# A change to a kernel

A Trainium2 kernel in Tile. Each change is traced through the code before it is run; then its result is given, and at the end why.

## The inputs

From the reference program:

~~~python
D_MODEL = 2048
BATCH = 1
SEQ = 256
DEPTH = 1
N_MEM = 256
D_MIX = 2 * D_MODEL
D_SSD = D_MIX // 2
D_SC = D_MIX - D_SSD
SSD_HEADDIM = 64
SSD_HEADS = D_SSD // SSD_HEADDIM
SSD_GROUPS = 4
SSD_STATE = 128
SSD_CONV = 4
SSD_CHUNK = 256
D_XBC = D_SSD + 2 * SSD_GROUPS * SSD_STATE
DT_MIN = 1e-3
DT_MAX = 1e-1
SC_CONV = 3
SC_GROUPS = 16
XA_HEADS = 4
XA_HEADDIM = 128
D_XA = XA_HEADS * XA_HEADDIM
D_FF = ((8 * D_MODEL + 3 * 256 - 1) // (3 * 256)) * 256
NORM_EPS = 1e-5
D_IN_PROJ = D_SSD + D_XBC + SSD_HEADS + 3 * D_SC
IN_SPLITS = [D_SSD,
             D_SSD + D_XBC,
             D_SSD + D_XBC + SSD_HEADS,
             D_SSD + D_XBC + SSD_HEADS + D_SC,
             D_SSD + D_XBC + SSD_HEADS + 2 * D_SC]
kernel_name = "hybrid_ssd_shortconv_memxattn_trunk"
~~~

The reference program's inputs, by name, type and shape:

~~~text
x: float32 [1, 256, 2048]
mem: float32 [1, 256, 2048]
norm_mix: float32 [1, 2048]
w_in: float32 [1, 2048, 11296]
ssd_conv_w: float32 [1, 4, 3072]
ssd_conv_b: float32 [1, 3072]
dt_bias: float32 [1, 32]
a_log: float32 [1, 32]
d_skip: float32 [1, 32]
ssd_norm: float32 [1, 2048]
sc_conv_w: float32 [1, 3, 2048]
sc_norm: float32 [1, 2048]
w_out: float32 [1, 4096, 2048]
mem_norm: float32 [2048]
norm_xa: float32 [1, 2048]
w_q: float32 [1, 2048, 512]
w_k: float32 [1, 2048, 512]
w_v: float32 [1, 2048, 512]
w_o: float32 [1, 512, 2048]
norm_ffn: float32 [1, 2048]
w_gate: float32 [1, 2048, 5632]
w_up: float32 [1, 2048, 5632]
w_down: float32 [1, 5632, 2048]
norm_final: float32 [2048]
~~~

## The kernel

This version passes the check below. Parts that the changes do not touch are left out, as marked.

~~~python
import concourse.bass as bass
import concourse.tile as tile
from concourse import mybir
F32 = mybir.dt.float32
F32R = mybir.dt.float32r
AF = mybir.ActivationFunctionType
ALU = mybir.AluOpType
PSUM = bass.MemoryType.PSUM
DRAM = bass.MemoryType.DRAM
T = 256
D = 2048
KT = D // 128
FF = 5632
FT = FF // 128
H = 32
EPS = 1e-5
NEG = -3.0e38
XSCALE = 128.0 ** -0.5
_W = [("nmem", 16), ("nmix", 16), ("nxa", 16), ("nffn", 16), ("nfin", 16),
      ("nssd", 16), ("nsc", 16), ("cw", 96), ("cb", 24), ("sw", 48),
      ("dsk", 16), ("dtb", 32), ("alog", 32)]
VOFF, _o = {}, 0
for _n, _k in _W:
    VOFF[_n] = _o
    _o += _k
NV = _o
ZT, XT, BT, CT = 0, 16, 32, 36
UT, SBT, SCT = 0, 16, 32
def stream_plan():
    p = []
    p += [(("k0",), 512), (("v0",), 512)]
    for kt in range(1, KT):
        p.append((("kv", kt), 1024))
    for g in range(4):
        for t in [BT + g, CT + g] + [ZT + 4 * g + j for j in range(4)] + [XT + 4 * g + j for j in range(4)]:
            p += [(("a", t, c), 1024) for c in range(2)]
    for j in range(16):
        for t in (SCT + j, UT + j, SBT + j):
            p += [(("b", t, c), 1024) for c in range(2)]
    for t, c in [(0, 0), (1, 0), (2, 0), (0, 1), (1, 1), (2, 1)] + [(t, c) for t in range(3, 16) for c in range(2)]:
        p += [(("wo", t, 2 * c), 1024), (("wo", t, 2 * c + 1), 1024)]
    for t, c in [(0, 0), (1, 0), (0, 1), (1, 1), (2, 0), (2, 1), (3, 0), (3, 1)]:
        p.append((("q", t, c), 1024))
    for c in range(8):
        p.append((("o", c), 1024))
    for m, t, c in [("g", 0, 0), ("u", 0, 0), ("g", 1, 0), ("u", 1, 0),
                    ("g", 0, 1), ("u", 0, 1), ("g", 1, 1), ("u", 1, 1)]:
        p.append(((m, t, c), 1024))
    for t in range(2, FT):
        for m in "gu":
            p += [((m, t, c), 1024) for c in range(2)]
    for t, c in down_order():
        p.append((("d", t, c), 512 if c == 5 else 1024))
    return p
def down_order():
    o = [(0, 0), (0, 1), (1, 0), (1, 1), (0, 2), (0, 3), (0, 4), (0, 5),
         (1, 2), (1, 3), (1, 4), (1, 5)]
    for t in range(2, 16):
        o += [(t, c) for c in range(6)]
    return o
def trunk(tc, wst, vecs, xp, mp, wdt_in, outp):
    nc = tc.nc
    plan = stream_plan()
    index = {k: i for i, (k, _) in enumerate(plan)}
    offs, o = [], 0
    for _, w in plan:
        offs.append(o)
        o += 128 * w
    from contextlib import ExitStack
    with ExitStack() as ctx:
        E = ctx.enter_context
        cp = E(tc.tile_pool(name="const", bufs=1))
        rawp = E(tc.tile_pool(name="raw", bufs=6))
        hip = E(tc.tile_pool(name="hi", bufs=4))
        lop = E(tc.tile_pool(name="lo", bufs=4))
        sp = E(tc.tile_pool(name="slots", bufs=68))
        tp = E(tc.tile_pool(name="tmp", bufs=8))
        accp = E(tc.tile_pool(name="acc", bufs=4, space=PSUM))
        mscp = E(tc.tile_pool(name="msc", bufs=4, space=PSUM))
        drp = E(tc.tile_pool(name="scr", bufs=1, space=DRAM))
        E(tc.manual_schedule(engines={mybir.EngineType.PE, mybir.EngineType.SP}))
        cnt = [0]
        def nm(s):
            cnt[0] += 1
            return f"{s}{cnt[0]}"
        def slot(shape=(128, 512), dt=F32):
            return sp.tile(list(shape), dt, tag="s", name=nm("s"))
        def tmp(shape=(128, T)):
            return tp.tile(list(shape), F32, tag="t", name=nm("t"))
        def acc():
            return accp.tile([128, 512], F32, tag="a", name=nm("a"))
        def msc():
            return mscp.tile([128, 512], F32, tag="m", name=nm("m"))
        mm = nc.tensor.matmul
        act = nc.scalar.activation
        tt = nc.vector.tensor_tensor
        ts = nc.vector.tensor_scalar
        stt = nc.vector.scalar_tensor_tensor
        gtt = nc.gpsimd.tensor_tensor
        raws, his, los = {}, {}, {}
        nload, nsplit = [0], [0]
        before = {}
        def load_to(n):
            while nload[0] < min(n, len(plan)):
                i = nload[0]
                w = plan[i][1]
                for f in before.pop(i, ()):
                    f()
                r = rawp.tile([128, 1024], F32, tag="r", name=nm("r"))
                nc.sync.dma_start(r[:, :w], wst[offs[i]:offs[i] + 128 * w].rearrange("(p n) -> p n", p=128))
                raws[i] = r
                nload[0] += 1
        def split_to(n):
            while nsplit[0] < min(n, len(plan)):
                i = nsplit[0]
                key, w = plan[i]
                r = raws.pop(i)
                h = hip.tile([128, 1024], F32R, tag="h", name=nm("h"))
                l = lop.tile([128, 1024], F32R, tag="l", name=nm("l"))
                n = 2 if key[0] in ("q", "o") else 1
                for j in range(n):
                    c = slice(j * w // n, (j + 1) * w // n)
                    (nc.any.tensor_copy if i > 1 else nc.scalar.copy)(h[:, c], r[:, c])
                    tt(l[:, c], r[:, c], h[:, c].bitcast(F32), ALU.subtract)
                los[i] = l
                his[i] = h
                nsplit[0] += 1
        vec = cp.tile([128, NV], F32, name="vec")
        def v(name, i):
            return vec[:, VOFF[name] + i:VOFF[name] + i + 1]
        def hilo_scaled(src, gain):
            a = slot(dt=F32R)
            act(a[:, 0:T], src, AF.Identity, scale=gain)
            stt(a[:, T:], src, gain, a[:, 0:T].bitcast(F32), ALU.mult, ALU.subtract)
            return a
        def hilo(src, engine=nc.vector):
            a = slot(dt=F32R)
            nc.scalar.copy(a[:, 0:T], src)
            engine.tensor_tensor(a[:, T:], src, a[:, 0:T].bitcast(F32), op=ALU.subtract)
            return a
        def evac_sum(ps, dst):
            t = tmp()
            nc.scalar.copy(t, ps[:, T:])
            tt(dst, ps[:, 0:T], t, ALU.add)
        def flip(src):
            ps = msc()
            for i, a in enumerate(src):
                for tb in range(2):
                    nc.tensor.transpose(ps[:, i * T + tb * 128:i * T + tb * 128 + 128],
                                        a[:, tb * 128:tb * 128 + 128], ident)
            return ps
        def small(name):
            return cp.tile([128, 2], F32, tag=name, name=nm(name), bufs=4)
        def feature_sums(src):
            ps = flip(src)
            e = small("rv")
            n = len(src)
            with tc.high_priority():
                if n == 1:
                    nc.vector.tensor_reduce(e, ps[:, 0:T].rearrange("p (b f) -> p b f", b=2),
                                            axis=mybir.AxisListType.X, op=ALU.add)
                else:
                    nc.vector.tensor_reduce(e, ps[:, 0:n * T].rearrange("p (i b f) -> p b i f", i=n, b=2),
                                            axis=mybir.AxisListType.XY, op=ALU.add)
            return e
        def feature_squares(src):
            ps = flip([src])
            e = small("rv")
            j = tmp()
            for tb in range(2):
                act(j[:, tb * 128:tb * 128 + 128], ps[:, tb * 128:tb * 128 + 128], AF.Square,
                    accum_out=e[:, tb:tb + 1])
            return e
        def inv_rms(e, n):
            r = small("rr")
            with tc.high_priority():
                ts(e, e, 1.0 / n, EPS, ALU.mult, ALU.add)
                gtt(r, e, half, op=ALU.pow)
            return r
        def bcast(r):
            ps = msc()
            for tb in range(2):
                nc.tensor.transpose(ps[:, tb * 128:tb * 128 + 128],
                                    r[:, tb:tb + 1].to_broadcast([128, 128]), ident)
            return ps
        now = [0]
        procs = []
        ready = {}
        def step():
            alive = []
            cur = list(procs)
            procs.clear()
            for p in cur:
                try:
                    next(p)
                    alive.append(p)
                except StopIteration:
                    pass
            procs[:0] = alive
        def done(k):
            ready[k] = now[0]
        def is_ready(k):
            return ready.get(k, 1 << 30) < now[0]
        AHEAD = 6
        def unit(parts, post=None):
            first = [index[k] for k in parts[0][0]]
            last = max([index[k] for ks, _ in parts for k in ks])
            load_to(last + AHEAD - 1)
            split_to(last + 1)
            for i, (ks, fn) in enumerate(parts):
                fn()
                if i == 0:
                    step()
                    split_to(last + 3)
            load_to(last + AHEAD)
            if post is not None:
                procs.append(post)
            now[0] += 1
        def fin(key):
            i = index[key]
            return his[i], los.get(i)
        def mm_tile(ps, key, acts, k0, start, stop, fold=False):
            h, l = fin(key)
            n = plan[index[key]][1] // 128
            for k in range(n):
                a = acts[k0 + k]
                if fold:
                    w = h[:, k * 128:k * 128 + 128]
                    mm(ps[:, 0:T], w, a[:, 0:T], start=start and k == 0, stop=False)
                    mm(ps[:, 0:T], w, a[:, T:], start=False, stop=False)
                    mm(ps[:, 0:T], l[:, k * 128:k * 128 + 128], a[:, 0:T], start=False, stop=stop and k == n - 1)
                    continue
                mm(ps, h[:, k * 128:k * 128 + 128], a, start=start and k == 0, stop=False)
                mm(ps[:, 0:T], l[:, k * 128:k * 128 + 128], a[:, 0:T], start=False, stop=stop and k == n - 1)
        U = cp.tile([128, T], F32, name="U")
        ident = cp.tile([128, 128], F32, name="ident")
        half = cp.tile([128, 2], F32, name="half")
        c0 = VOFF["nmem"] + 16
        wdt = slot()
        mraw, xraw = {}, {}
        def load_pair(src, dst, i):
            t = slot()
            nc.sync.dma_start(t, src[i])
            dst[i] = t
        nc.gpsimd.memset(half, -0.5)
        act(small("rv"), half, AF.Identity)
        nc.sync.dma_start(vec[:, 0:c0], vecs[:, 0:c0])
        mraw[0] = slot()
        nc.sync.dma_start(mraw[0][:, 0:T], mp[0][:, 0:T])
        before[1] = [lambda: nc.sync.dma_start(mraw[0][:, T:], mp[0][:, T:])]
        before[4] = [lambda: nc.sync.dma_start(vec[:, c0:], vecs[:, c0:])]
        for p in range(1, 8):
            before.setdefault(2 * p + 1, []).append(lambda p=p: load_pair(mp, mraw, p))
        for p in range(8):
            before.setdefault(p + 4, []).append(lambda p=p: load_pair(xp, xraw, p))
        before.setdefault(13, []).append(lambda: nc.sync.dma_start(wdt, wdt_in))
        load_to(4)
        nc.gpsimd.memset(U, 1.0)
        nc.gpsimd.affine_select(out=ident, in_=U[:, 128:], pattern=[[1, 128]], compare_op=ALU.is_equal,
                                fill=0.0, base=0, channel_multiplier=-1)
        nc.gpsimd.affine_select(out=U[:, 0:128], in_=U[:, 0:128], pattern=[[1, 128]], compare_op=ALU.is_ge,
                                fill=0.0, base=0, channel_multiplier=-1)
        warm = msc()
        for _ in range(4):
            mm(warm[:, 0:T], U[:, 128:], U, start=True, stop=True)
        mh = {}
        def prep_mem(kt):
            mh[kt] = hilo_scaled(mraw[kt // 2][:, (kt % 2) * T:(kt % 2) * T + T], v("nmem", kt))
        kacc = [acc() for _ in range(4)]
        vacc = [msc() for _ in range(2)]
        xn = {}
        def sumsq_add(state, sq):
            if state:
                gtt(state[0], state[0], sq, op=ALU.add)
            else:
                state.append(sq)
        def x_norm():
            st = []
            for i in range(8):
                while i not in xraw:
                    yield
                sq = slot()
                act(sq, xraw[i], AF.Square)
                sumsq_add(st, sq)
                yield
            r = inv_rms(feature_sums([st[0][:, 0:T], st[0][:, T:]]), D)
            yield
            yield
            rb = bcast(r)
            rbs = slot()
            with tc.high_priority():
                nc.scalar.copy(rbs[:, 0:T], rb[:, 0:T])
            for kt in range(KT):
                x = xraw[kt // 2][:, (kt % 2) * T:(kt % 2) * T + T]
                stt(x, x, v("nmix", kt), rbs[:, 0:T], ALU.mult, ALU.mult)
                a = slot(dt=F32R)
                nc.scalar.copy(a[:, 0:T], x)
                gtt(a[:, T:], x, a[:, 0:T].bitcast(F32), op=ALU.subtract)
                xn[kt] = a
                if now[0] < 15:
                    yield
        def mem_stats():
            st = []
            for i in range(8):
                sq = slot()
                act(sq, mraw[i], AF.Square)
                sumsq_add(st, sq)
                yield
            yield
            r = inv_rms(feature_sums([st[0][:, 0:T], st[0][:, T:]]), D)
            yield
            yield
            rb = bcast(r)
            yield
            for p in range(2):
                for i in range(2):
                    k = KTs[p][:, i * T:i * T + T]
                    tt(k, k, rb[:, 0:T], ALU.mult)
                yield
            for mb in range(2):
                ts(Vs[mb], Vs[mb], r[:, mb:mb + 1], None, ALU.mult)
        procs.append(x_norm())
        def kv_unit(kt):
            def part_k(key):
                h, l = fin(key)
                a = mh[kt]
                s, e = kt == 0, kt == KT - 1
                for t in range(4):
                    mm(kacc[t], h[:, t * 128:t * 128 + 128], a, start=s, stop=False)
                    mm(kacc[t][:, 0:T], l[:, t * 128:t * 128 + 128], a[:, 0:T], start=False, stop=e)
            def part_v(key, o):
                h, l = fin(key)
                a = mh[kt]
                s, e = kt == 0, kt == KT - 1
                for mb in range(2):
                    ah, al = a[:, mb * 128:mb * 128 + 128], a[:, T + mb * 128:T + mb * 128 + 128]
                    mm(vacc[mb], ah, h[:, o:o + 512], start=s, stop=False)
                    mm(vacc[mb], ah, l[:, o:o + 512], start=False, stop=False)
                    mm(vacc[mb], al, h[:, o:o + 512], start=False, stop=e)
            def loads():
                if kt + 2 < KT:
                    prep_mem(kt + 2)
            if kt == 0:
                unit([([("k0",)], lambda: (part_k(("k0",)), loads())), ([("v0",)], lambda: part_v(("v0",), 0))])
            else:
                key = ("kv", kt)
                unit([([key], lambda: (part_k(key), part_v(key, 512), loads()))])
        with tc.manual_schedule(engines={mybir.EngineType.Activation, mybir.EngineType.DVE}):
            prep_mem(0)
            split_to(1)
            split_to(2)
            prep_mem(1)
        for kt in range(KT):
            kv_unit(kt)
        KTs, Vs = [], []
        def kv_post():
            for p in range(2):
                kk = slot()
                for i in range(2):
                    evac_sum(kacc[2 * p + i], kk[:, i * T:i * T + T])
                KTs.append(kk)
            for mb in range(2):
                vv = slot()
                nc.scalar.copy(vv, vacc[mb])
                Vs.append(vv)
            for _ in range(12):
                yield
            yield from mem_stats()
        procs.append(kv_post())
        dtn = cp.tile([128, 2, H], F32, name="dtn")
        acs = cp.tile([128, 2, H], F32, name="acs")
        scr = drp.tile([H, 384], F32, name="acsT")
        def dt_proc():
            ps = msc()
            for kt in range(KT):
                c = kt % 4
                mm(ps[32 * c:32 * c + 32, 0:T], wdt[:, kt * H:kt * H + H],
                   xraw[kt // 2][:, (kt % 2) * T:(kt % 2) * T + T], start=kt < 4, stop=kt >= 12)
            a = tmp()
            nc.scalar.copy(a, ps[:, 0:T])
            yield
            ps = flip([a])
            with tc.high_priority():
                d = tmp((128, 2, H))
                nc.vector.tensor_reduce(d, ps[:, 0:T].rearrange("p (b c h) -> p b h c", b=2, c=4),
                                        axis=mybir.AxisListType.X, op=ALU.add)
                bias = vec[:, VOFF["dtb"]:VOFF["dtb"] + H].unsqueeze(1).to_broadcast([128, 2, H])
                tt(d, d, bias, ALU.add)
                e = tmp((128, 2, H))
                act(e, d, AF.Abs)
                act(e, e, AF.Exp, scale=-1.0)
                na = tmp((128, H))
                act(na, vec[:, VOFF["alog"]:VOFF["alog"] + H], AF.Exp)
                s = tmp((128, 2, H))
                ts(s, e, 2.0, None, ALU.add)
                nc.vector.reciprocal(s, s)
                tt(s, s, e, ALU.mult)
                s2 = tmp((128, 2, H))
                tt(s2, s, s, ALU.mult)
                p = tmp((128, 2, H))
                ts(p, s2, 1.0 / 17, None, ALU.mult)
                for c in (15, 13, 11, 9, 7, 5, 3):
                    stt(p, p, 1.0 / c, s2, ALU.add, ALU.mult)
                stt(p, p, 1.0, s, ALU.add, ALU.mult)
                ts(d, d, 0.0, None, ALU.max)
                stt(dtn, p, 2.0, d, ALU.mult, ALU.add)
                adt = tmp((128, 2, H))
                stt(adt, dtn, -1.0, na.unsqueeze(1).to_broadcast([128, 2, H]), ALU.mult, ALU.mult)
            done("dt")
            yield
            yield
            yield
            ps = msc()
            mm(ps[:, 0:H], U[:, 0:128], adt[:, 0, :], start=True, stop=True)
            mm(ps[:, H:2 * H], U[:, 128:], adt[:, 0, :], start=True, stop=False)
            mm(ps[:, H:2 * H], U[:, 0:128], adt[:, 1, :], start=False, stop=True)
            pt = msc()
            mm(pt[0:H, 0:T], adt[:, 0, :], U, start=True, stop=False)
            mm(pt[0:H, 128:T], adt[:, 1, :], U[:, 0:128], start=False, stop=True)
            nc.scalar.copy(acs, ps[:, 0:2 * H].rearrange("p (b c) -> p b c", b=2))
            at = slot()
            nc.scalar.copy(at[0:H, 0:T], pt[0:H, 0:T])
            nc.scalar.copy(at[0:H, T:384], pt[0:H, 128:T])
            nc.scalar.dma_start(scr, at[0:H, 0:384])
            yield from decay(0)
        procs.append(dt_proc())
        ys = {}
        decs = {}
        def decay(g):
            h0 = 8 * g
            full, part = [], []
            for i in range(4):
                t = slot()
                nc.scalar.dma_start(t.rearrange("p (h l) -> p h l", h=2),
                                  scr[h0 + 2 * i:h0 + 2 * i + 2, 0:T].unsqueeze(0).to_broadcast([128, 2, T]))
                full.append(t)
            for i in range(2):
                t = slot()
                nc.scalar.dma_start(t.rearrange("p (h l) -> p h l", h=4),
                                  scr[h0 + 4 * i:h0 + 4 * i + 4, T:384].unsqueeze(0).to_broadcast([128, 4, 128]))
                part.append(t)
            for i in range(4):
                t = full[i].rearrange("p (h l) -> p h l", h=2)
                gtt(t, t, acs[:, 0, h0 + 2 * i:h0 + 2 * i + 2].unsqueeze(2).to_broadcast([128, 2, T]),
                    op=ALU.subtract)
                nc.gpsimd.affine_select(out=t[:, :, 0:128], in_=t[:, :, 0:128], pattern=[[0, 2], [1, 128]],
                                        compare_op=ALU.is_ge, fill=NEG, base=0, channel_multiplier=-1)
                if i % 2:
                    t = part[i // 2].rearrange("p (h l) -> p h l", h=4)
                    k = h0 + 4 * (i // 2)
                    gtt(t, t, acs[:, 1, k:k + 4].unsqueeze(2).to_broadcast([128, 4, 128]), op=ALU.subtract)
                    nc.gpsimd.affine_select(out=t, in_=t, pattern=[[0, 4], [1, 128]],
                                            compare_op=ALU.is_ge, fill=NEG, base=0, channel_multiplier=-1)
            yield
            yield
            yield
            for t in full + part:
                act(t, t, AF.Exp)
            decs[g] = (full, part)
            done(("dec", g))
        cbs = {}
        bct = {}
        def conv_post(ps, ct, dst, key):
            u = tmp()
            evac_sum(ps, u)
            a = tmp()
            act(a, u, AF.Identity, bias=v("cb", ct), scale=v("cw", 4 * ct + 3))
            for k in (2, 1, 0):
                d = 3 - k
                stt(a[:, d:], u[:, 0:T - d], v("cw", 4 * ct + k), a[:, d:], ALU.mult, ALU.add)
            act(dst, a, AF.Silu)
            done(key)
        def b_post(g, ps):
            bct[g] = slot()
            conv_post(ps, 16 + g, bct[g][:, 0:T], ("B", g))
            return
            yield
        def c_post(g, ps):
            conv_post(ps, 20 + g, bct[g][:, T:], ("C", g))
            yield
            yield
            cb = msc()
            bt, ct = bct[g][:, 0:T], bct[g][:, T:]
            mm(cb[:, 0:T], bt[:, 0:128], ct, start=True, stop=True)
            mm(cb[:, T:384], bt[:, 128:], ct[:, 128:], start=True, stop=True)
            yield
            while not is_ready(("dec", g)):
                yield
            full, part = decs[g]
            cs = slot()
            nc.scalar.copy(cs[:, 0:384], cb[:, 0:384])
            for i in range(4):
                t = full[i].rearrange("p (h l) -> p h l", h=2)
                tt(t, t, cs[:, 0:T].unsqueeze(1).to_broadcast([128, 2, T]), ALU.mult)
                if i % 2 == 0:
                    t = part[i // 2].rearrange("p (h l) -> p h l", h=4)
                    tt(t, t, cs[:, T:384].unsqueeze(1).to_broadcast([128, 4, 128]), ALU.mult)
                done(("S", g, i))
                if i % 2:
                    yield
        yzs = {}
        def xs_post(g, j, ps):
            t = 4 * g + j
            xs = slot()
            conv_post(ps, t, xs[:, 0:T], ("xs", t))
            yield
            yield
            pt = msc()
            for tb in range(2):
                nc.tensor.transpose(pt[:, tb * 128:tb * 128 + 128], xs[:, tb * 128:tb * 128 + 128], ident)
            yield
            xd = xs[:, T:].rearrange("p (b h f) -> p b h f", b=2, h=2)
            tt(xd, pt[:, 0:T].rearrange("p (b h f) -> p b h f", b=2, h=2),
               dtn[:, :, 2 * t:2 * t + 2].unsqueeze(3).to_broadcast([128, 2, 2, 64]), ALU.mult)
            done(("xd", t))
            yield
            while not is_ready(("S", g, j)):
                yield
            yield
            full, part = decs[g]
            yp = msc()
            f = full[j]
            q = part[j // 2]
            qo = (j % 2) * 256
            for i in range(2):
                mm(yp[64 * i:64 * i + 64, 0:T], xd[:, 0, i, :], f[:, i * T:i * T + T], start=True, stop=False)
            for i in range(2):
                mm(yp[64 * i:64 * i + 64, 128:T], xd[:, 1, i, :], q[:, qo + i * 128:qo + i * 128 + 128],
                   start=False, stop=True)
            yield
            yz = xs[:, 0:T]
            stt(yz, xs[:, 0:T], v("dsk", t), yp[:, 0:T], ALU.mult, ALU.add)
            while not is_ready(("z", t)):
                yield
            gtt(yz, yz, szs[t], op=ALU.mult)
            yzs[t] = yz
            sq = tmp()
            act(sq, yz, AF.Square)
            st = sst.setdefault(g, [])
            if not st:
                st.append(slot()[:, 0:T])
                nc.gpsimd.tensor_copy(st[0], sq)
            else:
                gtt(st[0], st[0], sq, op=ALU.add)
            done(("yz", t))
            if j == 3:
                yield
                yield from norm_group([(yzs[4 * g + i], v("nssd", 4 * g + i), 4 * g + i) for i in range(4)],
                                      lambda a: feature_sums([a]), sst[g][0], 512, ("ssd", g))
        def norm_group(items, sums, sq, n, key):
            r = inv_rms(sums(sq), n)
            yield
            rb = bcast(r)
            yield
            for src, gain, dst in items:
                y = tmp()
                stt(y, src, gain, rb[:, 0:T], ALU.mult, ALU.mult)
                ys[dst] = hilo(y, engine=nc.gpsimd if dst < 16 else nc.vector)
                if dst % 2:
                    yield
            done(key)
        sst = {}
        szs = {}
        def z_post(t, ps):
            u = tmp()
            evac_sum(ps, u)
            sz = slot()[:, 0:T]
            act(sz, u, AF.Silu)
            szs[t] = sz
            done(("z", t))
            return
            yield
        def std_unit(m, t, post):
            ps = acc()
            unit([([(m, t, 0)], lambda: mm_tile(ps, (m, t, 0), xn, 0, True, False)),
                  ([(m, t, 1)], lambda: mm_tile(ps, (m, t, 1), xn, 8, False, True))],
                 post(ps))
        for g in range(4):
            if g:
                procs.append(decay(g))
            std_unit("a", BT + g, lambda ps: b_post(g, ps))
            std_unit("a", CT + g, lambda ps: c_post(g, ps))
            for j in range(4):
                std_unit("a", ZT + 4 * g + j, lambda ps: z_post(4 * g + j, ps))
            for j in range(4):
                std_unit("a", XT + 4 * g + j, lambda ps: xs_post(g, j, ps))
        scc, scv = {}, {}
        def scc_post(j, ps):
            c = slot()
            evac_sum(ps, c[:, 0:T])
            scc[j] = c
            return
            yield
        def scu_post(j, ps):
            u = tmp()
            evac_sum(ps, u)
            c = scc[j]
            tt(u, u, c[:, 0:T], ALU.mult)
            a = c[:, T:]
            ts(a, u, v("sw", 3 * j + 2), None, ALU.mult)
            for k in (1, 0):
                d = 2 - k
                stt(a[:, d:], u[:, 0:T - d], v("sw", 3 * j + k), a[:, d:], ALU.mult, ALU.add)
            scv[j] = a
            return
            yield
        def scb_post(j, ps):
            u = tmp()
            evac_sum(ps, u)
            a = scv[j]
            tt(a, a, u, ALU.mult)
            yield
            if j < 14:
                yield
            yield from norm_group([(a, v("nsc", j), 16 + j)], feature_squares, a, 128, ("sc", j))
        for j in range(16):
            std_unit("b", SCT + j, lambda ps: scc_post(j, ps))
            std_unit("b", UT + j, lambda ps: scu_post(j, ps))
            std_unit("b", SBT + j, lambda ps: scb_post(j, ps))
        hp = {}
        h1g = {}
        h1s = []
        def load_x(p):
            t = slot()
            nc.sync.dma_start(t, xp[p])
            hp[p] = t
        def sum_sq(state, src):
            sq = tmp()
            act(sq, src, AF.Square)
            if state:
                gtt(state[0], state[0], sq, op=ALU.add)
            else:
                a = slot()[:, 0:T]
                nc.gpsimd.tensor_copy(a, sq)
                state.append(a)
        def wo_post(t, ps):
            s = tmp()
            evac_sum(ps, s)
            h = hp[t // 2][:, (t % 2) * T:(t % 2) * T + T]
            tt(h, s, h, ALU.add)
            h1g[t] = hilo_scaled(h, v("nxa", t))
            sum_sq(h1s, h)
            if t == 15:
                done("h1")
            return
            yield
        waccs = {}
        def wo_unit(t, c):
            if c == 0:
                waccs[t] = acc()
                if t % 2 == 0:
                    load_x(t // 2)
            ps = waccs[t]
            unit([([("wo", t, 2 * c + i)],
                   lambda i=i: mm_tile(ps, ("wo", t, 2 * c + i), ys, 16 * c + 8 * i, c == 0 and i == 0, c == 1 and i == 1))
                  for i in range(2)], wo_post(t, ps) if c == 1 else None)
# ... lines 657 to 659 left out
        def xa_scale():
            while not is_ready("h1"):
                yield
            r = inv_rms(feature_sums([h1s[0]]), D)
            sc = cp.tile([128, 2], F32, name="xsc")
            ts(sc, r, XSCALE, None, ALU.mult)
            xa["sc"] = sc
            done("xsc")
        procs.append(xa_scale())
        os_ = {}
        def q_post(h, ps):
# ... lines 671 to 681 left out
            mx = cp.tile([128, 2], F32, tag="mx", name=nm("mx"), bufs=2)
# ... lines 683 to 686 left out
            sm = cp.tile([128, 2], F32, tag="sm", name=nm("sm"), bufs=2)
# ... lines 688 to 709 left out
        def q_part(t, c):
            if c == 0:
                qacc[t] = acc()
            return ([("q", t, c)], lambda: mm_tile(qacc[t], ("q", t, c), h1g, 8 * c, c == 0, c == 1))
# ... lines 714 to 722 left out
        def o_post(t, ps):
            h = hp[t // 2][:, (t % 2) * T:(t % 2) * T + T]
            tt(h, ps[:, 0:T], h, ALU.add)
            h2g[t] = hilo_scaled(h, v("nffn", t))
            sum_sq(h2s, h)
            if t == 15:
                done("h2")
            return
            yield
        def o_mm(ps, t, hs):
            h, l = fin(("o", t // 2))
            for k in hs:
                c = (t % 2) * 512 + k * 128
                a = os_[k]
                mm(ps[:, 0:T], h[:, c:c + 128], a[:, 0:T], start=k == 0, stop=False)
                mm(ps[:, 0:T], h[:, c:c + 128], a[:, T:], start=False, stop=False)
                mm(ps[:, 0:T], l[:, c:c + 128], a[:, 0:T], start=False, stop=k == 3)
        oacc = {}
        def o_unit(t, hs):
            oacc[t] = ps = acc()
            unit([([("o", t // 2)], lambda: o_mm(ps, t, hs))], o_post(t, ps) if 3 in hs else None)
        def advance():
            step()
            now[0] += 1
# ... lines 747 to 763 left out
        def ffn_scale():
            while not is_ready("h2"):
                yield
            r = inv_rms(feature_sums([h2s[0]]), D)
            yield
            rb = bcast(r)
            yield
            t = cp.tile([128, T], F32, name="frb")
            nc.scalar.copy(t, rb[:, 0:T])
            ff["rb"] = t
            done("frb")
# ... lines 775 to 777 left out
        def g_post(t, ps):
            while not is_ready("frb"):
                yield
            u = tmp()
            evac_sum(ps, u)
            tt(u, u, ff["rb"], ALU.mult)
            s = tmp()
            act(s, u, AF.Silu)
            gate[t] = s
            done(("gate", t))
        def u_post(t, ps):
            while not is_ready("frb"):
                yield
            u = tmp()
            evac_sum(ps, u)
            tt(u, u, ff["rb"], ALU.mult)
            tt(u, u, gate[t], ALU.mult)
            gs[t] = hilo(u)
        facc = {}
        def f_part(m, t, c):
            if c == 0:
                facc[m, t] = acc()
            return ([(m, t, c)], lambda: mm_tile(facc[m, t], (m, t, c), h2g, 8 * c, c == 0, c == 1))
        def f_post(m, t):
            return (g_post if m == "g" else u_post)(t, facc[m, t])
# ... lines 803 to 854 left out
def _pairs(a):
    import numpy as np
    return np.ascontiguousarray(a.T.reshape(8, 2, 128, T).transpose(0, 2, 1, 3).reshape(8, 128, 512))
def _cols(a):
    import numpy as np
    a = np.asarray(a)
    n = a.shape[0] // 128
    return a.reshape(n, 128, -1).transpose(1, 0, 2).reshape(128, -1)
def _weights(i):
    import numpy as np
    w_in = np.asarray(i["w_in"])[0]
    blk = {}
    def tiles(w, ck):
        k, n = w.shape
        return w.reshape(k // 128, 128, n // 128, 128).transpose(2, 1, 0, 3)
    blk["a"] = tiles(w_in[:, 0:5120], 8)
    blk["b"] = tiles(w_in[:, 5152:], 8)
    blk["wo"] = tiles(np.asarray(i["w_out"])[0], 8)
    blk["q"] = tiles(np.asarray(i["w_q"])[0], 8)
    blk["g"] = tiles(np.asarray(i["w_gate"])[0], 8)
    blk["u"] = tiles(np.asarray(i["w_up"])[0], 8)
    blk["d"] = tiles(np.asarray(i["w_down"])[0], 8)
    o = tiles(np.asarray(i["w_o"])[0], 4)
    wk, wv = np.asarray(i["w_k"])[0], np.asarray(i["w_v"])[0]
    plan = stream_plan()
    out = np.empty(sum(128 * w for _, w in plan), np.float32)
    p = 0
    for key, w in plan:
        m = key[0]
        if m == "k0":
            c = wk[0:128]
        elif m == "v0":
            c = wv[0:128]
        elif m == "kv":
            s = slice(key[1] * 128, key[1] * 128 + 128)
            c = np.concatenate([wk[s], wv[s]], axis=1)
        elif m == "o":
            c = o[2 * key[1]:2 * key[1] + 2].transpose(1, 0, 2, 3)
        else:
            c = blk[m][key[1]][:, 8 * key[2]:8 * key[2] + w // 128]
        out[p:p + 128 * w] = c.reshape(-1)
        p += 128 * w
    return out
def _vectors(i):
    import numpy as np
    g = {k: np.asarray(a) for k, a in i.items() if a.ndim <= 3}
    part = {
        "nmix": _cols(g["norm_mix"][0]), "nmem": _cols(g["mem_norm"]), "nxa": _cols(g["norm_xa"][0]),
        "nffn": _cols(g["norm_ffn"][0]), "nfin": _cols(g["norm_final"]), "nssd": _cols(g["ssd_norm"][0]),
        "nsc": _cols(g["sc_norm"][0]), "cw": _cols(g["ssd_conv_w"][0].T), "cb": _cols(g["ssd_conv_b"][0]),
        "sw": _cols(g["sc_conv_w"][0].T), "dsk": _cols(np.repeat(g["d_skip"][0], 64)),
        "dtb": np.broadcast_to(g["dt_bias"][0], (128, H)), "alog": np.broadcast_to(g["a_log"][0], (128, H)),
    }
    return np.ascontiguousarray(np.concatenate([part[n] for n, _ in _W], axis=1))
def pack(inputs):
    import numpy as np
    return {
        "in_w_dram": _weights(inputs),
        "in_v_dram": _vectors(inputs),
        "in_x_dram": _pairs(np.asarray(inputs["x"])[0]),
        "in_m_dram": _pairs(np.asarray(inputs["mem"])[0]),
        "in_dt_dram": np.ascontiguousarray(_cols(np.asarray(inputs["w_in"])[0][:, 5120:5152])),
    }
def build(nc, shapes):
    aps = [nc.dram_tensor(n, s, F32, kind="ExternalInput").ap() for n, s in shapes.items()]
    out = nc.dram_tensor("out_0_dram", (8, 128, 512), F32, kind="ExternalOutput").ap()
    with tile.TileContext(nc) as tc:
        trunk(tc, *aps, out)
def kernel(**inputs):
    import numpy as np
    import concourse.bacc as bacc
    from concourse.bass_utils import run_bass_kernel_spmd
    arrays = pack(inputs)
    nc = bacc.Bacc("TRN2", target_bir_lowering=False, num_devices=1)
    build(nc, {n: a.shape for n, a in arrays.items()})
    r = run_bass_kernel_spmd(nc, [arrays], core_ids=[0])
    o = np.asarray(r.results[0]["out_0_dram"])
    return np.ascontiguousarray(
        o.reshape(8, 128, 2, T).transpose(3, 0, 2, 1).reshape(1, T, D))
~~~

## The check

Each version is built for the chip and then run in the instruction-level simulator with its race detector on. The run must end, and the outputs must be finite and agree with the reference within bounds. A version can fail by a data race, a semaphore race, a deadlock, NaN or inf, wrong values, a read of memory that it has not written, or a refusal by the build. The simulator fills memory that was never written with NaN and refuses most reads of bytes that still belong to an earlier tile. Tile gives a tile its slot at its first write; tiles of one tag take their slots in the order in which the code first writes them, while other ready work may be reordered; a deadlock over slots is found when the kernel is built.

## Change 1, to the kernel above

~~~diff
--- before.py
+++ after.py
@@ -26,14 +26,17 @@
 NV = _o
 ZT, XT, BT, CT = 0, 16, 32, 36
 UT, SBT, SCT = 0, 16, 32
+FIRST = (BT, CT, ZT, ZT + 1)
 def stream_plan():
     p = []
     p += [(("k0",), 512), (("v0",), 512)]
     for kt in range(1, KT):
         p.append((("kv", kt), 1024))
+    p += [(("a", t, c), 1024) for c in range(2) for t in FIRST]
     for g in range(4):
         for t in [BT + g, CT + g] + [ZT + 4 * g + j for j in range(4)] + [XT + 4 * g + j for j in range(4)]:
-            p += [(("a", t, c), 1024) for c in range(2)]
+            if t not in FIRST:
+                p += [(("a", t, c), 1024) for c in range(2)]
     for j in range(16):
         for t in (SCT + j, UT + j, SBT + j):
             p += [(("b", t, c), 1024) for c in range(2)]
@@ -58,7 +61,7 @@
     for t in range(2, 16):
         o += [(t, c) for c in range(6)]
     return o
-def trunk(tc, wst, vecs, xp, mp, wdt_in, outp):
+def trunk(tc, wst, vecs, xp, xtp, mp, wdt_in, outp):
     nc = tc.nc
     plan = stream_plan()
     index = {k: i for i, (k, _) in enumerate(plan)}
@@ -214,7 +217,7 @@
                     split_to(last + 3)
             load_to(last + AHEAD)
             if post is not None:
-                procs.append(post)
+                procs.extend(post if isinstance(post, list) else [post])
             now[0] += 1
         def fin(key):
             i = index[key]
@@ -247,13 +250,22 @@
         nc.sync.dma_start(vec[:, 0:c0], vecs[:, 0:c0])
         mraw[0] = slot()
         nc.sync.dma_start(mraw[0][:, 0:T], mp[0][:, 0:T])
-        before[1] = [lambda: nc.sync.dma_start(mraw[0][:, T:], mp[0][:, T:])]
-        before[4] = [lambda: nc.sync.dma_start(vec[:, c0:], vecs[:, c0:])]
+        xtok = {}
+        def load_tok(i):
+            t = slot()
+            nc.sync.dma_start(t, xtp[i // 4][:, (i % 4) * 512:(i % 4) * 512 + 512])
+            xtok[i] = t
+        def ahead_of(i, f):
+            before.setdefault(i, []).append(f)
+        ahead_of(1, lambda: nc.sync.dma_start(mraw[0][:, T:], mp[0][:, T:]))
         for p in range(1, 8):
-            before.setdefault(2 * p + 1, []).append(lambda p=p: load_pair(mp, mraw, p))
+            ahead_of(2 * p + 1, lambda p=p: load_pair(mp, mraw, p))
+        for i in range(8):
+            ahead_of(5 + i // 2, lambda i=i: load_tok(i))
+        ahead_of(6, lambda: nc.sync.dma_start(vec[:, c0:], vecs[:, c0:]))
         for p in range(8):
-            before.setdefault(p + 4, []).append(lambda p=p: load_pair(xp, xraw, p))
-        before.setdefault(13, []).append(lambda: nc.sync.dma_start(wdt, wdt_in))
+            ahead_of(9 + p, lambda p=p: load_pair(xp, xraw, p))
+        ahead_of(12, lambda: nc.sync.dma_start(wdt, wdt_in))
         load_to(4)
         nc.gpsimd.memset(U, 1.0)
         nc.gpsimd.affine_select(out=ident, in_=U[:, 128:], pattern=[[1, 128]], compare_op=ALU.is_equal,
@@ -274,30 +286,40 @@
                 gtt(state[0], state[0], sq, op=ALU.add)
             else:
                 state.append(sq)
+        def until(u):
+            while now[0] < u:
+                yield
+        xr = {}
         def x_norm():
-            st = []
+            yield from until(3)
+            sx = cp.tile([128, 2, 4], F32, name="sx")
             for i in range(8):
-                while i not in xraw:
+                while i not in xtok:
                     yield
-                sq = slot()
-                act(sq, xraw[i], AF.Square)
-                sumsq_add(st, sq)
-                yield
-            r = inv_rms(feature_sums([st[0][:, 0:T], st[0][:, T:]]), D)
-            yield
-            yield
+                j = slot()
+                act(j, xtok[i], AF.Square, accum_out=sx[:, i // 4, i % 4:i % 4 + 1])
+                if i % 2:
+                    yield
+            e = small("rv")
+            with tc.high_priority():
+                nc.vector.tensor_reduce(e, sx, axis=mybir.AxisListType.X, op=ALU.add)
+            r = inv_rms(e, D)
+            xr["r"] = cp.tile([128, 2], F32, name="xr")
+            nc.vector.tensor_copy(xr["r"], r)
+            yield from until(8)
             rb = bcast(r)
             rbs = slot()
             with tc.high_priority():
                 nc.scalar.copy(rbs[:, 0:T], rb[:, 0:T])
             for kt in range(KT):
                 x = xraw[kt // 2][:, (kt % 2) * T:(kt % 2) * T + T]
-                stt(x, x, v("nmix", kt), rbs[:, 0:T], ALU.mult, ALU.mult)
+                u = tmp()
+                stt(u, x, v("nmix", kt), rbs[:, 0:T], ALU.mult, ALU.mult)
                 a = slot(dt=F32R)
-                nc.scalar.copy(a[:, 0:T], x)
-                gtt(a[:, T:], x, a[:, 0:T].bitcast(F32), op=ALU.subtract)
+                nc.scalar.copy(a[:, 0:T], u)
+                tt(a[:, T:], u, a[:, 0:T].bitcast(F32), ALU.subtract)
                 xn[kt] = a
-                if now[0] < 15:
+                if kt % 2:
                     yield
         def mem_stats():
             st = []
@@ -319,7 +341,69 @@
                 yield
             for mb in range(2):
                 ts(Vs[mb], Vs[mb], r[:, mb:mb + 1], None, ALU.mult)
+        dtn = cp.tile([128, 2, H], F32, name="dtn")
+        acs = cp.tile([128, 2, H], F32, name="acs")
+        scr = drp.tile([H, 384], F32, name="acsT")
+        def dt_proc():
+            yield from until(13)
+            w3 = wdt.rearrange("p (k h) -> p k h", h=H)
+            tt(w3, w3, vec[:, VOFF["nmix"]:VOFF["nmix"] + KT].unsqueeze(2).to_broadcast([128, KT, H]), ALU.mult)
+            yield from until(15)
+            ps = msc()
+            for kt in range(KT):
+                c = kt % 4
+                mm(ps[32 * c:32 * c + 32, 0:T], wdt[:, kt * H:kt * H + H],
+                   xraw[kt // 2][:, (kt % 2) * T:(kt % 2) * T + T], start=kt < 4, stop=kt >= 12)
+            a = tmp()
+            nc.scalar.copy(a, ps[:, 0:T])
+            yield
+            ps = flip([a])
+            with tc.high_priority():
+                d = tmp((128, 2, H))
+                nc.vector.tensor_reduce(d, ps[:, 0:T].rearrange("p (b c h) -> p b h c", b=2, c=4),
+                                        axis=mybir.AxisListType.X, op=ALU.add)
+                tt(d, d, xr["r"].unsqueeze(2).to_broadcast([128, 2, H]), ALU.mult)
+                bias = vec[:, VOFF["dtb"]:VOFF["dtb"] + H].unsqueeze(1).to_broadcast([128, 2, H])
+                tt(d, d, bias, ALU.add)
+                e = tmp((128, 2, H))
+                act(e, d, AF.Abs)
+                act(e, e, AF.Exp, scale=-1.0)
+                na = tmp((128, H))
+                act(na, vec[:, VOFF["alog"]:VOFF["alog"] + H], AF.Exp)
+                s = tmp((128, 2, H))
+                ts(s, e, 2.0, None, ALU.add)
+                nc.vector.reciprocal(s, s)
+                tt(s, s, e, ALU.mult)
+                s2 = tmp((128, 2, H))
+                tt(s2, s, s, ALU.mult)
+                p = tmp((128, 2, H))
+                ts(p, s2, 1.0 / 17, None, ALU.mult)
+                for c in (15, 13, 11, 9, 7, 5, 3):
+                    stt(p, p, 1.0 / c, s2, ALU.add, ALU.mult)
+                stt(p, p, 1.0, s, ALU.add, ALU.mult)
+                ts(d, d, 0.0, None, ALU.max)
+                stt(dtn, p, 2.0, d, ALU.mult, ALU.add)
+                adt = tmp((128, 2, H))
+                stt(adt, dtn, -1.0, na.unsqueeze(1).to_broadcast([128, 2, H]), ALU.mult, ALU.mult)
+            done("dt")
+            yield
+            yield
+            yield
+            ps = msc()
+            mm(ps[:, 0:H], U[:, 0:128], adt[:, 0, :], start=True, stop=True)
+            mm(ps[:, H:2 * H], U[:, 128:], adt[:, 0, :], start=True, stop=False)
+            mm(ps[:, H:2 * H], U[:, 0:128], adt[:, 1, :], start=False, stop=True)
+            pt = msc()
+            mm(pt[0:H, 0:T], adt[:, 0, :], U, start=True, stop=False)
+            mm(pt[0:H, 128:T], adt[:, 1, :], U[:, 0:128], start=False, stop=True)
+            nc.scalar.copy(acs, ps[:, 0:2 * H].rearrange("p (b c) -> p b c", b=2))
+            at = slot()
+            nc.scalar.copy(at[0:H, 0:T], pt[0:H, 0:T])
+            nc.scalar.copy(at[0:H, T:384], pt[0:H, 128:T])
+            nc.scalar.dma_start(scr, at[0:H, 0:384])
+            yield from decay(0)
         procs.append(x_norm())
+        procs.append(dt_proc())
         def kv_unit(kt):
             def part_k(key):
                 h, l = fin(key)
@@ -366,64 +450,7 @@
             for _ in range(12):
                 yield
             yield from mem_stats()
-        procs.append(kv_post())
-        dtn = cp.tile([128, 2, H], F32, name="dtn")
-        acs = cp.tile([128, 2, H], F32, name="acs")
-        scr = drp.tile([H, 384], F32, name="acsT")
-        def dt_proc():
-            ps = msc()
-            for kt in range(KT):
-                c = kt % 4
-                mm(ps[32 * c:32 * c + 32, 0:T], wdt[:, kt * H:kt * H + H],
-                   xraw[kt // 2][:, (kt % 2) * T:(kt % 2) * T + T], start=kt < 4, stop=kt >= 12)
-            a = tmp()
-            nc.scalar.copy(a, ps[:, 0:T])
-            yield
-            ps = flip([a])
-            with tc.high_priority():
-                d = tmp((128, 2, H))
-                nc.vector.tensor_reduce(d, ps[:, 0:T].rearrange("p (b c h) -> p b h c", b=2, c=4),
-                                        axis=mybir.AxisListType.X, op=ALU.add)
-                bias = vec[:, VOFF["dtb"]:VOFF["dtb"] + H].unsqueeze(1).to_broadcast([128, 2, H])
-                tt(d, d, bias, ALU.add)
-                e = tmp((128, 2, H))
-                act(e, d, AF.Abs)
-                act(e, e, AF.Exp, scale=-1.0)
-                na = tmp((128, H))
-                act(na, vec[:, VOFF["alog"]:VOFF["alog"] + H], AF.Exp)
-                s = tmp((128, 2, H))
-                ts(s, e, 2.0, None, ALU.add)
-                nc.vector.reciprocal(s, s)
-                tt(s, s, e, ALU.mult)
-                s2 = tmp((128, 2, H))
-                tt(s2, s, s, ALU.mult)
-                p = tmp((128, 2, H))
-                ts(p, s2, 1.0 / 17, None, ALU.mult)
-                for c in (15, 13, 11, 9, 7, 5, 3):
-                    stt(p, p, 1.0 / c, s2, ALU.add, ALU.mult)
-                stt(p, p, 1.0, s, ALU.add, ALU.mult)
-                ts(d, d, 0.0, None, ALU.max)
-                stt(dtn, p, 2.0, d, ALU.mult, ALU.add)
-                adt = tmp((128, 2, H))
-                stt(adt, dtn, -1.0, na.unsqueeze(1).to_broadcast([128, 2, H]), ALU.mult, ALU.mult)
-            done("dt")
-            yield
-            yield
-            yield
-            ps = msc()
-            mm(ps[:, 0:H], U[:, 0:128], adt[:, 0, :], start=True, stop=True)
-            mm(ps[:, H:2 * H], U[:, 128:], adt[:, 0, :], start=True, stop=False)
-            mm(ps[:, H:2 * H], U[:, 0:128], adt[:, 1, :], start=False, stop=True)
-            pt = msc()
-            mm(pt[0:H, 0:T], adt[:, 0, :], U, start=True, stop=False)
-            mm(pt[0:H, 128:T], adt[:, 1, :], U[:, 0:128], start=False, stop=True)
-            nc.scalar.copy(acs, ps[:, 0:2 * H].rearrange("p (b c) -> p b c", b=2))
-            at = slot()
-            nc.scalar.copy(at[0:H, 0:T], pt[0:H, 0:T])
-            nc.scalar.copy(at[0:H, T:384], pt[0:H, 128:T])
-            nc.scalar.dma_start(scr, at[0:H, 0:384])
-            yield from decay(0)
-        procs.append(dt_proc())
+        procs.insert(0, kv_post())
         ys = {}
         decs = {}
         def decay(g):
@@ -575,12 +602,19 @@
             unit([([(m, t, 0)], lambda: mm_tile(ps, (m, t, 0), xn, 0, True, False)),
                   ([(m, t, 1)], lambda: mm_tile(ps, (m, t, 1), xn, 8, False, True))],
                  post(ps))
+        fps = [acc() for _ in FIRST]
+        for c in range(2):
+            for i in (0, 2):
+                posts = [b_post(0, fps[0]), c_post(0, fps[1])] if i == 0 else [z_post(0, fps[2]), z_post(1, fps[3])]
+                unit([([("a", FIRST[k], c)],
+                       lambda k=k: mm_tile(fps[k], ("a", FIRST[k], c), xn, 8 * c, c == 0, c == 1)) for k in (i, i + 1)],
+                     posts if c else None)
         for g in range(4):
             if g:
                 procs.append(decay(g))
-            std_unit("a", BT + g, lambda ps: b_post(g, ps))
-            std_unit("a", CT + g, lambda ps: c_post(g, ps))
-            for j in range(4):
+                std_unit("a", BT + g, lambda ps: b_post(g, ps))
+                std_unit("a", CT + g, lambda ps: c_post(g, ps))
+            for j in range(0 if g else 2, 4):
                 std_unit("a", ZT + 4 * g + j, lambda ps: z_post(4 * g + j, ps))
             for j in range(4):
                 std_unit("a", XT + 4 * g + j, lambda ps: xs_post(g, j, ps))
@@ -912,6 +946,7 @@
         "in_w_dram": _weights(inputs),
         "in_v_dram": _vectors(inputs),
         "in_x_dram": _pairs(np.asarray(inputs["x"])[0]),
+        "in_xt_dram": np.ascontiguousarray(np.asarray(inputs["x"]).reshape(2, 128, D)),
         "in_m_dram": _pairs(np.asarray(inputs["mem"])[0]),
         "in_dt_dram": np.ascontiguousarray(_cols(np.asarray(inputs["w_in"])[0][:, 5120:5152])),
     }
~~~

### Trace

1. The hunks, in order.
   - `FIRST` and `stream_plan`: eight "a" chunks are reordered to follow the kv chunks.
   - `trunk` gains `xtp`.
   - `unit` accepts a list of posts.
   - Preload schedule: `xtok` tiles (tag "s"), `vec` tail, `xraw` and `wdt` move.
   - `x_norm`: token-layout squares into `sx`, `xr`, tag "t" temporaries; `xraw` is no longer overwritten.
   - `dt_proc` moves earlier, scales `wdt` by nmix and `d` by `xr`.
   - `kv_post` goes to the front of `procs`.
   - Four `fps` accumulators (tag "a") and shortened g=0 loops.
   - `pack` gains `in_xt_dram`.

2. Plan against use. Indices: k0=0, v0=1, ("kv",kt)=kt+1, so kv ends at 16. FIRST is (32,36,0,1). Indices 17 to 20 are c=0 and 21 to 24 are c=1. The units run `for c`, `for i in (0, 2)`, giving (17,18), (19,20), (21,22), (23,24). The g=0 remainder is tiles 2,3,16..19, matching `range(0 if g else 2, 4)` then X. For g=1..3 no tile is in FIRST (33.., 37.., 4.., 20..). `_weights` packs by key through the same plan. Consumption order equals stream order.

3. Hi/lo rings. In unit (17,18), `split_to(19)` and, after part 0, `split_to(21)` make tiles 17 to 20 current: four, equal to `bufs=4`. Tile 21 is split in the next unit only after part 0 there, when 17 and 18 have had their last PE reads. No wait points forward on the PE.

4. Preload times. Unit kt ends with `load_to(kt+7)`, so indices to kt+6 are traced.
   - Tokens sit before indices 5 to 8; index 8 is traced at the end of unit 2, and `until(3)` starts reading at now=3.
   - The `vec` tail precedes index 6; its first printed reader is nmix at now=8.
   - `xraw[p]` precedes index 9+p, traced by the end of unit 3+p; `x_norm` reads pair p at now=8+p.
   - `wdt` precedes index 12, traced in unit 6; first use is now=13.
   - `mraw[p]` stays before 2p+1; `prep_mem(2p)` runs in unit 2p-2, which has loaded through 2p+3.

   Every key exists and every DMA is traced before its reader.

5. `x_norm` by hand. now=3: i=0,1; now=4: 2,3; now=5: 4,5; now=6: 6,7; now=7: reduce, `inv_rms`, copy to `xr["r"]`; now=8: `bcast` and kt=0,1; now=15: kt=14,15. Does unit 16 find `xn[0..7]`, and unit 18 `xn[8..15]`? Yes, `xn[15]` is set in the step of now=15.
   `accum_out=sx[:, i // 4, i % 4:i % 4 + 1]` covers all 2x4 columns once each, so the reduction over X reads no unwritten bytes. Does the accumulator add onto old contents? `feature_squares` writes a fresh `e` with the same operand, one column per call, and its results are right, so the write replaces.

6. Layout. `x.reshape(2, 128, D)` puts token tb*128+p at partition p, and `xtp[i // 4]` with column blocks of 512 sums all 2048 features. So `e[p,tb]` has the layout that `bcast` expects: column tb becomes free columns tb*128.. of every partition. `pack` order w, v, x, xt, m, dt equals the parameter order wst, vecs, xp, xtp, mp, wdt_in.

7. dt algebra. Does dropping the in-place scaling change the result? `w3` [128,16,32] times nmix [128,16] broadcast scales feature row (kt, partition), the contraction index. The matmul uses raw `xraw`, which `x_norm` now leaves intact because `stt(u, x, ...)` writes a temporary. After `flip`, `d` is [token p, tb, h], and `xr["r"].unsqueeze(2)` supplies the rms factor before the bias. The product equals the old one. The last transformer-side residual is reloaded by `load_x`, so nothing needs scaled `xraw`.

8. PSUM tag "m", 4 slots. Order: warm, vacc0, vacc1, `rb` (now=8), dt `ps` (now=15), flip (16). `rb` takes the fourth. dt `ps` takes warm's, whose only accesses are the early matmuls. Flip takes `rb`'s after the `rbs` copy, or one of the others freed. The dt `ps` matmuls use four quadrants: `start=kt < 4` clears only bank x quadrant, as the Trainium skill's PSUM page states, so c=0..3 do not clear each other. All 128 partitions are written before `nc.scalar.copy(a, ps[:, 0:T])`.
   At now=19 two tiles, `ps` and `pt`, are evacuated at once; at now=21 `cb` follows and is read at step 23, after `done(("dec", 0))` at 22. At most three are held, and no reader depends on a later PE instruction.

9. PSUM tag "a", 4 slots. `fps[0]` is written in part 0 of unit 16, ahead of the step that traces `evac_sum(kacc...)`. Is that a PE cycle? The evacuations run on ACT and DVE and need only kv matmuls already issued on the PE; those engines are outside the manual schedule here. `fps[0]` waits and is released. The remaining `kacc` reads are traced in the same step because `kv_post` is at the front, before `fps[1]`.
   `fps` all live to now=18/19. In unit 19, after part 0, `b_post` and `c_post` evacuate 0 and 1; unit 20 needs one slot, then its step traces both `z_post` calls; unit 21 takes another. The fifth write depends only on earlier matmuls, so no cycle arises.

10. Accumulation. For each `fps[k]`, `start` is set on c=0,k=0 only and `stop` on the c=1 last. The four accumulators are distinct one-bank tiles, so interleaving clears no other group's bits. `lambda k=k` binds k; c is late-bound but `unit` calls `fn()` inside the same iteration. For c=0 the posts are generators created and never advanced, so no instruction is emitted. In the c=1 list `b_post` runs before `c_post`, so `bct[0]` exists.

11. Slots, tag "s", 68. First writes to now=15: mraw 8, mh 16, xtok 8, j 8, xraw 8, wdt 1, rbs 1, xn 16 = 66. Two `kk` bring 68; afterwards reuse draws on mh, xtok and j, whose readers are all earlier. At now=28 mraw 8, xn 16, K/V 4, decay 12 and others remain. SP in order never waits on a slot whose release needs a later load.

12. Tag "t", 8 slots. `u` in `x_norm` is written by DVE and read by ACT and DVE, then freed. dt holds a, d, e, na, s, s2, p, adt; `a` is free after the flip. Only `adt` survives to now=19, and its matmuls precede `b_post`'s work in the code. No cycle.

13. Space in bytes: raw 24576, hi 16384, lo 16384, slots 139264, tmp 8192, total 204800. Printed constants: vec 1440, U 1024, ident 512, half 32, dtn 256, acs 256, frb 1024, xsc 32, rv and rr 256, mx and sm 128, giving 4960. `sx` and `xr` add 32 each. The sum is 209824 against about 212,800, about 3,000 spare. Left-out lines may hold more constants; the growth is 64 bytes.

14. Moved code. `decay` is called by `dt_proc` first at now=19, after its `def` has executed. `dtn` is written at now=16, before `xs_post` reads it at 25 or later. `acs` and `scr` are written before `decay(0)` reads them in the same step. The removed block held no other name.

15. Weighing: no step left a fault. The riskiest new access is `dt_proc`'s early read of `xraw` and the scaled `wdt` at now=15, closed by `ahead_of(9 + p, ...)` with `stt(u, x, ...)` leaving `xraw` raw. Next is the four-bank hold of `fps`, closed by the step after part 0. The forecast is a pass, with the remaining doubt on slot scheduling in the builder.

Verdict before the run: it passes the check (chance of passing: 86 in 100).

### Result

The version passed the check. It also gave the right result on a Trainium2 chip.

## Why change 1 passed

A near version deadlocked:

~~~text
DeadlockException: Deadlock detected!
Tile h183_800 (needed by I-802, BassInstAnyTensorCopy from kernel.py::126) is waiting for a slot of tag 'h' of pool 'hi' (bufs=4); all of that tag's slots are held by h151_674, h159_686, h177_756, h181_780.
Tile a154_680 (needed by I-690, InstMatmult from kernel.py::236) is waiting for a slot of tag 'a' of pool 'acc' (bufs=4); all of that tag's slots are held by a10_113, a11_114, a12_115, a13_116.
Tile r191_864 (needed by I-865, InstDMACopy from kernel.py::113) is waiting for a slot of tag 'r' of pool 'raw' (bufs=6); all of that tag's slots are held by r153_678, r158_684, r179_776, r180_778, r185_820, r186_822.
[cut]
~~~

From that version to this one:

~~~diff
--- before.py
+++ after.py
@@ -451,5 +451,5 @@
                 yield
             yield from mem_stats()
-        procs.append(kv_post())
+        procs.insert(0, kv_post())
         ys = {}
         decs = {}
~~~

The easiest place to break is the step of unit `("a", FIRST[0], 0)`, at now=16. `fps[0]` is the fifth tile of tag "a", which has four slots, so its first matmul needs a `kacc` tile to be evacuated. `evac_sum` first writes a tag "t" temporary. In the same step `dt_proc` resumes and allocates `d`, also tag "t". `d` reads `flip([a])`, whose PE transposes stand behind the `fps[0]` matmul in the manual PE order.

`procs.insert(0, kv_post())` puts the evacuation temporaries ahead of `d`; they need only kv matmuls already issued. With `procs.append(kv_post())`, `d` is first written before them. They wait for `d`, `d` for the transposes, the transposes for the matmul, and the matmul for the evacuation.

The message shows `a154_680`, needed by I-690, waiting while `a10_113` to `a13_116` hold all four slots. Only `acc()` makes tiles of tag "a"; its first four calls are `kacc` and its fifth is `fps[0]`, so the holders are `kacc` and I-690 is an `fps[0]` matmul. The "h" and "r" waits follow from the stalled PE. No printed line names a tag "t" wait, so that link comes from the code and the stated rule that tiles of one tag are first written in code order. The kernel before the change appended `kv_post` before `dt_proc`.

The trace in hindsight. The forecast was right. Step 9 came nearest: it named the `fps[0]` wait on `kacc` and the front position of `kv_post`. Its reason is false: "traced in the same step because `kv_post` is at the front". Appended, `kv_post` would still run in that step, before `fps[1]`; the front position matters for the first-write order of tag "t" against `d`. Step 12 lists `d` and the other `dt_proc` temporaries but does not set the `evac_sum` temporaries against them, so its "No cycle" is true here but not shown. Step 3 misreads `split_to`: its line `n = 2 if key[0] in ("q", "o") else 1` overwrites the bound of the loop, so each call here splits one tile at most. In unit (17,18) `split_to(21)` splits only tile 19, and tile 20 is split at the start of the next unit; the four-tile count and the place of tile 21 still hold. Step 15 ranks `xraw` and `wdt` as the riskiest access and misses this order. The 66 and 68 of step 11 and the byte sum of step 13 recount correctly. The pass settles the doubt on slot scheduling and the accumulator-replacement inference of step 5.

To carry over. When generators that allocate from a shared tag are reordered or resumed in one step, check that a temporary needed to free a PSUM slot is first written before any same-tag tile whose input sits on the manual PE queue behind the matmul waiting for that slot.
